# Final RMS norm and output store: reciprocal root placed in PSUM with an SBUF copy, and the output scaling divided between the Vector and GpSimd engines

A Trainium2 kernel in raw Bass, reviewed for correctness before it was run.

## The reference

~~~python
import jax, jax.numpy as jnp
from jax import lax
import numpy as np
D_MODEL = 2048
BATCH = 1
SEQ = 256
DEPTH = 1
PLE_DIM = 256
MIX_WIDTH = D_MODEL
HG_KEY = 128
HG_VAL = 128
HG_WIDTH = MIX_WIDTH // 2
HG_HEADS = HG_WIDTH // HG_KEY
ATT_HEAD_DIM = 128
ATT_WIDTH = MIX_WIDTH - HG_WIDTH
ATT_HEADS = ATT_WIDTH // ATT_HEAD_DIM
DILATED_BRANCHES = ((128, 1), (512, 4), (2048, 16))
ATT_BLOCK = 128
CHUNK = 64
D_FF = 5632
CONV_WIDTH = 3
EPS = 1e-6
IN_SIZES = (HG_WIDTH, HG_WIDTH, HG_WIDTH, HG_WIDTH, ATT_WIDTH, ATT_WIDTH, ATT_WIDTH)
IN_COLS = sum(IN_SIZES)
def rms_norm(x, w):
    x32 = x.astype(jnp.float32)
    y = x32 * lax.rsqrt(jnp.mean(x32 * x32, axis=-1, keepdims=True) + EPS)
    return (y * w.astype(jnp.float32)).astype(x.dtype)
def hgrn2_mixer(q_raw, f_raw, i_raw, g_raw, lb, norm_w):
    B, S, _ = q_raw.shape
    f32 = jnp.float32
    q = jax.nn.silu(q_raw.astype(f32)).reshape(B, S, HG_HEADS, HG_KEY)
    lbh = lb.astype(f32).reshape(HG_HEADS, HG_KEY)
    f = lbh + (1.0 - lbh) * jax.nn.sigmoid(f_raw.astype(f32).reshape(B, S, HG_HEADS, HG_KEY))
    k = 1.0 - f
    logf = jnp.log(f)
    v = i_raw.astype(f32).reshape(B, S, HG_HEADS, HG_VAL)
    n_chunks = S // CHUNK
    def to_chunks(t):
        return t.reshape(B, n_chunks, CHUNK, HG_HEADS, t.shape[-1]).transpose(1, 0, 3, 2, 4)
    qc, kc, vc = to_chunks(q), to_chunks(k), to_chunks(v)
    bc = jnp.cumsum(to_chunks(logf), axis=3)
    causal = jnp.tril(jnp.ones((CHUNK, CHUNK), dtype=bool))
    def step(state, xs):
        qt, kt, vt, bt = xs
        inter = jnp.einsum('bhck,bhkv->bhcv', qt * jnp.exp(bt), state)
        rel = bt[:, :, :, None, :] - bt[:, :, None, :, :]
        decay = jnp.exp(jnp.where(causal[:, :, None], rel, -jnp.inf))
        scores = jnp.einsum('bhtk,bhsk,bhtsk->bhts', qt, kt, decay)
        intra = jnp.einsum('bhts,bhsv->bhtv', scores, vt)
        b_last = bt[:, :, -1, :]
        new_state = jnp.exp(b_last)[..., None] * state + jnp.einsum(
            'bhsk,bhsv->bhkv', kt * jnp.exp(b_last[:, :, None, :] - bt), vt)
        return new_state, inter + intra
    s0 = jnp.zeros((B, HG_HEADS, HG_KEY, HG_VAL), f32)
    _, oc = lax.scan(step, s0, (qc, kc, vc, bc))
    o = oc.transpose(1, 0, 3, 2, 4).reshape(B, S, HG_HEADS, HG_VAL)
    o = o * lax.rsqrt(jnp.mean(o * o, axis=-1, keepdims=True) + EPS)
    o = o.reshape(B, S, HG_WIDTH) * norm_w.astype(f32) * jax.nn.silu(g_raw.astype(f32))
    return o.astype(q_raw.dtype)
def dilated_branch(q, k, v, window, dilation):
    B, Sp, H, E = q.shape
    span = window // dilation
    nb = Sp // dilation // ATT_BLOCK
    def to_blocks(t):
        return t.reshape(B, nb, ATT_BLOCK, dilation, H, E).transpose(0, 3, 4, 1, 2, 5)
    def with_prev(t):
        prev = jnp.pad(t[:, :, :, :-1], ((0, 0), (0, 0), (0, 0), (1, 0), (0, 0), (0, 0)))
        return jnp.concatenate([prev, t], axis=4)
    qb = to_blocks(q)
    kw, vw = with_prev(to_blocks(k)), with_prev(to_blocks(v))
    s = jnp.einsum('brhnqe,brhnke->brhnqk', qb, kw) * (E ** -0.5)
    qi = jnp.arange(ATT_BLOCK)[:, None]
    kj = jnp.arange(2 * ATT_BLOCK)[None, :]
    dist = ATT_BLOCK + qi - kj
    blk = jnp.arange(nb)[:, None, None]
    valid = (dist >= 0) & (dist <= span) & ((blk > 0) | (kj >= ATT_BLOCK)[None])
    s = jnp.where(valid, s, -jnp.inf)
    lse = jax.nn.logsumexp(s, axis=-1)
    o = jnp.einsum('brhnqk,brhnke->brhnqe', jnp.exp(s - lse[..., None]), vw)
    o = o.transpose(0, 3, 4, 1, 2, 5).reshape(B, Sp, H, E)
    lse = lse.transpose(0, 3, 4, 1, 2).reshape(B, Sp, H)
    return o, lse
def dilated_attention_mixer(q_raw, k_raw, v_raw):
    B, S, _ = q_raw.shape
    unit = ATT_BLOCK * max(d for _, d in DILATED_BRANCHES)
    Sp = -(-S // unit) * unit
    def prep(t):
        t = t.astype(jnp.float32).reshape(B, S, ATT_HEADS, ATT_HEAD_DIM)
        return jnp.pad(t, ((0, 0), (0, Sp - S), (0, 0), (0, 0)))
    q, k, v = prep(q_raw), prep(k_raw), prep(v_raw)
    branches = [dilated_branch(q, k, v, w, d) for w, d in DILATED_BRANCHES]
    outs = jnp.stack([o for o, _ in branches])
    lses = jnp.stack([l for _, l in branches])
    wts = jax.nn.softmax(lses, axis=0)
    o = jnp.einsum('nbsh,nbshe->bshe', wts, outs)[:, :S]
    return o.reshape(B, S, ATT_WIDTH).astype(q_raw.dtype)
def conv_gated_mlp(u, w_up, conv_w, conv_b, w_down):
    S = u.shape[1]
    up = u @ w_up
    pad = jnp.pad(up, ((0, 0), (CONV_WIDTH - 1, 0), (0, 0)))
    up = conv_b + sum(pad[:, j:j + S] * conv_w[j] for j in range(CONV_WIDTH))
    gate, val = jnp.split(up, 2, axis=-1)
    return (jax.nn.gelu(gate, approximate=True) * val) @ w_down
def first_inputs(seed: int = 0) -> dict:
    key = jax.random.key(seed)
    ks = jax.random.split(key, 20)
    f32 = jnp.float32
    def nrm(k, shape, scale):
        return jax.random.normal(k, shape, f32) * scale
    def gain(k, shape):
        return 1.0 + 0.05 * jax.random.normal(k, shape, f32)
    L = DEPTH
    return {
        'x': nrm(ks[0], (BATCH, SEQ, D_MODEL), 1.0),
        'p': nrm(ks[1], (DEPTH, BATCH, SEQ, PLE_DIM), 1.0),
        'ln_mix_pre': gain(ks[2], (L, D_MODEL)),
        'w_in': nrm(ks[3], (L, D_MODEL, IN_COLS), D_MODEL ** -0.5),
        'lb_logits': nrm(ks[4], (L, HG_WIDTH), 0.1),
        'hgrn_norm': gain(ks[5], (L, HG_WIDTH)),
        'w_out': nrm(ks[6], (L, MIX_WIDTH, D_MODEL), MIX_WIDTH ** -0.5),
        'ln_mix_post': gain(ks[7], (L, D_MODEL)),
        'ln_ffn_pre': gain(ks[8], (L, D_MODEL)),
        'w_up': nrm(ks[9], (L, D_MODEL, 2 * D_FF), D_MODEL ** -0.5),
        'conv_w': nrm(ks[10], (L, CONV_WIDTH, 2 * D_FF), CONV_WIDTH ** -0.5),
        'conv_b': nrm(ks[11], (L, 2 * D_FF), 0.02),
        'w_down': nrm(ks[12], (L, D_FF, D_MODEL), D_FF ** -0.5),
        'ln_ffn_post': gain(ks[13], (L, D_MODEL)),
        'w_pe': nrm(ks[14], (L, PLE_DIM, D_MODEL), PLE_DIM ** -0.5),
        'w_pg': nrm(ks[15], (L, D_MODEL, D_MODEL), D_MODEL ** -0.5),
    }
def first_block(x, p, ln_mix_pre, w_in, lb_logits, hgrn_norm, w_out, ln_mix_post,
              ln_ffn_pre, w_up, conv_w, conv_b, w_down, ln_ffn_post, w_pe, w_pg):
    lb_all = jnp.cumsum(jax.nn.softmax(lb_logits.astype(jnp.float32), axis=0), axis=0)
    lb_all = lb_all - lb_all[0]
    split_at = [int(c) for c in np.cumsum(IN_SIZES)[:-1]]
    h = x
    for l in range(DEPTH):
        u = rms_norm(h, ln_mix_pre[l])
        hq, hf, hi, hg, aq, ak, av = jnp.split(u @ w_in[l], split_at, axis=-1)
        o_rec = hgrn2_mixer(hq, hf, hi, hg, lb_all[l], hgrn_norm[l])
        o_att = dilated_attention_mixer(aq, ak, av)
        mixed = jnp.concatenate([o_rec, o_att], axis=-1) @ w_out[l]
        h = h + rms_norm(mixed, ln_mix_post[l])
        y = conv_gated_mlp(rms_norm(h, ln_ffn_pre[l]), w_up[l], conv_w[l], conv_b[l], w_down[l])
        h = h + rms_norm(y, ln_ffn_post[l])
        h = h + (p[l] @ w_pe[l]) * jax.nn.sigmoid(h @ w_pg[l])
    return h
MEM_LEN = 256
HEAD_DIM = 128
N_CONV_GROUPS = 4
CONV_W = N_CONV_GROUPS * HEAD_DIM
CONV_K = 31
N_FOX_HEADS = 8
FOX_W = N_FOX_HEADS * HEAD_DIM
N_MEM_HEADS = 4
MEM_W = N_MEM_HEADS * HEAD_DIM
MIX_W = CONV_W + FOX_W + MEM_W
Q_BLOCK = 128
FORGET_BIAS_INIT = 2.0
SPLITS = (
    CONV_W,
    2 * CONV_W,
    3 * CONV_W,
    3 * CONV_W + FOX_W,
    3 * CONV_W + 2 * FOX_W,
    3 * CONV_W + 3 * FOX_W,
    3 * CONV_W + 3 * FOX_W + N_FOX_HEADS,
    3 * CONV_W + 4 * FOX_W + N_FOX_HEADS,
    3 * CONV_W + 4 * FOX_W + N_FOX_HEADS + MEM_W,
)
D_IN = 3 * CONV_W + 4 * FOX_W + N_FOX_HEADS + 2 * MEM_W
def rmsnorm(x, g):
    xf = x.astype(jnp.float32)
    y = xf * lax.rsqrt(jnp.mean(xf * xf, axis=-1, keepdims=True) + EPS)
    return (y * g.astype(jnp.float32)).astype(x.dtype)
def layernorm(x, g, b):
    xf = x.astype(jnp.float32)
    mu = jnp.mean(xf, axis=-1, keepdims=True)
    var = jnp.mean(jnp.square(xf - mu), axis=-1, keepdims=True)
    y = (xf - mu) * lax.rsqrt(var + EPS)
    return (y * g.astype(jnp.float32) + b.astype(jnp.float32)).astype(x.dtype)
def causal_depthwise_conv(u, w, b):
    y = lax.conv_general_dilated(
        u, w[:, None, :], window_strides=(1,), padding=[(CONV_K - 1, 0)],
        dimension_numbers=('NWC', 'WIO', 'NWC'), feature_group_count=u.shape[-1])
    return y + b
def fox_attention(q, k, v, logf):
    B, S, H, Dh = q.shape
    nb = S // Q_BLOCK
    cT = jnp.cumsum(logf, axis=1).transpose(0, 2, 1)
    qb = q.reshape(B, nb, Q_BLOCK, H, Dh).transpose(1, 0, 2, 3, 4)
    cb = cT.reshape(B, H, nb, Q_BLOCK).transpose(2, 0, 1, 3)
    k_pos = jnp.arange(S)
    scale = Dh ** -0.5
    def block(args):
        i, qi, ci = args
        s = jnp.einsum('bqhd,bkhd->bhqk', qi, k).astype(jnp.float32) * scale
        bias = ci[..., :, None] - cT[..., None, :]
        q_pos = i * Q_BLOCK + jnp.arange(Q_BLOCK)
        mask = k_pos[None, :] <= q_pos[:, None]
        s = jnp.where(mask, s + bias, -jnp.inf)
        p = jax.nn.softmax(s, axis=-1).astype(v.dtype)
        return jnp.einsum('bhqk,bkhd->bqhd', p, v)
    out = lax.map(block, (jnp.arange(nb), qb, cb))
    return out.transpose(1, 0, 2, 3, 4).reshape(B, S, H * Dh)
def memory_attention(q, mk, mv):
    B, S, H, Dh = q.shape
    s = jnp.einsum('bshd,bmhd->bhsm', q, mk).astype(jnp.float32) * (Dh ** -0.5)
    p = jax.nn.softmax(s, axis=-1).astype(mv.dtype)
    return jnp.einsum('bhsm,bmhd->bshd', p, mv).reshape(B, S, H * Dh)
def second_inputs(seed: int = 0) -> dict:
    key = jax.random.key(seed)
    ks = jax.random.split(key, 16)
    n = jax.random.normal
    f32 = jnp.float32
    return {
        "x": n(ks[0], (BATCH, SEQ, D_MODEL), f32),
        "mem": n(ks[1], (BATCH, MEM_LEN, D_MODEL), f32),
        "norm_g": 1.0 + 0.05 * n(ks[2], (DEPTH, D_MODEL), f32),
        "mem_norm_g": 1.0 + 0.05 * n(ks[3], (DEPTH, D_MODEL), f32),
        "w_in": n(ks[4], (DEPTH, D_MODEL, D_IN), f32) * D_MODEL ** -0.5,
        "b_f": FORGET_BIAS_INIT + 0.1 * n(ks[5], (DEPTH, N_FOX_HEADS), f32),
        "conv_w": n(ks[6], (DEPTH, CONV_K, CONV_W), f32) * CONV_K ** -0.5,
        "conv_b": 0.02 * n(ks[7], (DEPTH, CONV_W), f32),
        "conv_ln_g": 1.0 + 0.05 * n(ks[8], (DEPTH, CONV_W), f32),
        "conv_ln_b": 0.02 * n(ks[9], (DEPTH, CONV_W), f32),
        "w_conv_pw": n(ks[10], (DEPTH, CONV_W, CONV_W), f32) * CONV_W ** -0.5,
        "w_mem_kv": n(ks[11], (DEPTH, D_MODEL, 2 * MEM_W), f32) * D_MODEL ** -0.5,
        "w_out": n(ks[12], (DEPTH, MIX_W, D_MODEL), f32) * MIX_W ** -0.5,
        "final_g": 1.0 + 0.05 * n(ks[13], (D_MODEL,), f32),
    }
def second_block(x, mem, norm_g, mem_norm_g, w_in, b_f, conv_w, conv_b, conv_ln_g,
              conv_ln_b, w_conv_pw, w_mem_kv, w_out, final_g):
    B, S, _ = x.shape
    for l in range(DEPTH):
        h = rmsnorm(x, norm_g[l])
        proj = h @ w_in[l]
        (cv_a, cv_b, cv_gate, fq, fk, fv, f_logit, fox_gate,
         mq, mem_gate) = jnp.split(proj, SPLITS, axis=-1)
        u = cv_a * jax.nn.sigmoid(cv_b)
        u = causal_depthwise_conv(u, conv_w[l], conv_b[l])
        u = jax.nn.silu(layernorm(u, conv_ln_g[l], conv_ln_b[l]))
        y_conv = (u @ w_conv_pw[l]) * jax.nn.silu(cv_gate)
        logf = jax.nn.log_sigmoid(f_logit.astype(jnp.float32) + b_f[l].astype(jnp.float32))
        shp = (B, S, N_FOX_HEADS, HEAD_DIM)
        y_fox = fox_attention(fq.reshape(shp), fk.reshape(shp), fv.reshape(shp), logf)
        y_fox = y_fox * jax.nn.silu(fox_gate)
        mkv = rmsnorm(mem, mem_norm_g[l]) @ w_mem_kv[l]
        mk, mv = jnp.split(mkv, 2, axis=-1)
        mshp = (B, mem.shape[1], N_MEM_HEADS, HEAD_DIM)
        y_mem = memory_attention(mq.reshape(B, S, N_MEM_HEADS, HEAD_DIM),
                                 mk.reshape(mshp), mv.reshape(mshp))
        y_mem = y_mem * jax.nn.silu(mem_gate)
        y = jnp.concatenate([y_conv, y_fox, y_mem], axis=-1)
        x = x + y @ w_out[l]
    return rmsnorm(x, final_g)
def setup_inputs(seed=0):
    out = dict(first_inputs(seed))
    for name, value in second_inputs(seed + 1).items():
        if name != "x":
            out[name + "_2"] = value
    return out
def reference(
    x, p, ln_mix_pre, w_in, lb_logits, hgrn_norm, w_out, ln_mix_post, ln_ffn_pre, w_up, conv_w,
    conv_b, w_down, ln_ffn_post, w_pe, w_pg, mem_2, norm_g_2, mem_norm_g_2, w_in_2, b_f_2,
    conv_w_2, conv_b_2, conv_ln_g_2, conv_ln_b_2, w_conv_pw_2, w_mem_kv_2, w_out_2, final_g_2,
):
    x = first_block(
        x, p, ln_mix_pre, w_in, lb_logits, hgrn_norm, w_out, ln_mix_post, ln_ffn_pre, w_up,
        conv_w, conv_b, w_down, ln_ffn_post, w_pe, w_pg,
    )
    return second_block(
        x, mem_2, norm_g_2, mem_norm_g_2, w_in_2, b_f_2, conv_w_2, conv_b_2, conv_ln_g_2,
        conv_ln_b_2, w_conv_pw_2, w_mem_kv_2, w_out_2, final_g_2,
    )
_drawn_inputs = setup_inputs
def setup_inputs(seed=0):
    import zlib
    import numpy as np
    out = dict(_drawn_inputs(seed))
    spreads = {}
    factors = {'conv_b': 3.489,
     'mem_2': 3.391,
     'norm_g_2': 4.972,
     'mem_norm_g_2': 8.0,
     'b_f_2': 64.0,
     'conv_b_2': 39.043,
     'conv_ln_g_2': 42.152,
     'conv_ln_b_2': 171.871,
     'w_mem_kv_2': 3.228}
    for name, (base, spread) in spreads.items():
        noise = np.random.default_rng([zlib.crc32(name.encode()), seed]).standard_normal(out[name].shape)
        drawn = base * np.exp(spread * noise) if base else spread * noise
        out[name] = __import__('jax').numpy.asarray(drawn.astype(out[name].dtype))
    for name, factor in factors.items():
        out[name] = (out[name] * factor).astype(out[name].dtype)
    return out
~~~

## The kernel before

This version passed the check below.

Parts that the change does not touch are left out, as marked.

~~~python
from contextlib import ExitStack
import numpy as np
import concourse.bass as bass
from concourse import mybir
F32 = mybir.dt.float32
F32R = mybir.dt.float32r
BF16 = mybir.dt.bfloat16
U8 = mybir.dt.uint8
ALU = mybir.AluOpType
ACT = mybir.ActivationFunctionType
AX_X = mybir.AxisListType.X
P = 128
T = 256
D = 2048
KT = D // P
HEADS = 8
MEM_HEADS = 4
GROUPS = 4
TAPS = 31
FF = 5632
FT = FF // P
DOWN_CELLS = 11
BW = KT * P
NS = 4
EPS = 1e-6
SCALE = float(P) ** -0.5
LEVELS = 8
PARTS = 3
FOX_ROWS = 2 * PARTS * HEADS
QUARTERS = 4
WARM = 11
MASKED = -1e30
G_MIX, U_MIX = 0, 0
G_OUT, U_OUT = 60, 60
G_FILL, U_FILL = 76, 76
G_UP, U_UP = 80, 80
G_DOWN, U_DOWN = 168, 168
G_PE = 232
G_AHEAD = 238
G_PG, U_PG = 234, 184
G_CONV, U_CONV = 250, 200
G_FOX, U_FOX = 258, 208
G_MEM, U_MEM = 290, 240
G_CG, U_CG = 298, 248
G_PW = 302
G_OUT2, U_OUT2 = 303, 252
N_BLOCKS = 319
V = {}
# ... lines 49 to 57 left out
N_VEC = _vector_columns()
# ... lines 59 to 71 left out
def build(nc, a, out):
    with ExitStack() as ctx:
        def sem(name):
            return ctx.enter_context(nc.semaphore(name))
# ... lines 76 to 116 left out
        KB = 1024
# ... lines 118 to 194 left out
        fkT = work2("fkT", [P, T])
        fvT = work2("fvT", [P, T])
        fgx = work2("fgx", [P, T])
        fge = work2("fge", [P, T])
        fvtok = work2("fvtok", [P, 2, P])
        fs = work2("fs", [P, 4 * P])
        fpT = work2("fpT", [P, 4 * P])
        both_rows = work2("both_rows", [2 * FOX_ROWS, FOX_ROWS])
        fo = work2("fo", [P, T])
        zf = work2("zf", [FOX_ROWS, T])
        z1 = work2("z1", [FOX_ROWS, T])
        z2 = work2("z2", [FOX_ROWS, T])
        one8 = work2("one8", [FOX_ROWS, T])
        fox_rows = work2("fox_rows", [FOX_ROWS, 2 * HEADS + 2 + PARTS])
        cc = work2("cc", [FOX_ROWS, T])
        cpos = work2("cpos", [FOX_ROWS, T // 2])[:, :].bitcast(BF16)
        cneg = work2("cneg", [FOX_ROWS, T // 2])[:, :].bitcast(BF16)
        cpart = [work2(f"cpart{n}", [FOX_ROWS, T // 2])[:, :].bitcast(BF16) for n in range(2)]
        sq4 = work2("sq4", [P, 2, T])
        sq3 = sq4[:, 0, :]
        y_parts = (slice(0, 4), slice(4, 8), slice(8, 10), slice(10, 12), slice(12, 14), slice(14, 16))
        out_parts = (slice(0, 2), slice(2, 4), slice(4, 8), slice(8, 12), slice(12, 14), slice(14, 16))
        h4 = over("h4", a_at, 0, [P, KT, T])
        o_out = over("o_out", a_at, 16 * KB, [P, KT, T])
        assert at[0] <= nc.sbuf_top, at[0] - nc.sbuf_top
        ps = ctx.enter_context(nc.psum_tensor("ps", [P, 2, 2 * T], F32))
        ps_lev = ctx.enter_context(nc.psum_tensor("ps_lev", [P, 2, 2, T], F32))
        ps_sc = ctx.enter_context(nc.psum_tensor("ps_sc", [P, 2 * T], F32))
        ps_t = ctx.enter_context(nc.psum_tensor("ps_t", [P, 2 * T], F32))
        bank_a = ctx.enter_context(nc.psum_tensor("bank_a", [P, 2 * T], F32))
        ps_a, ps_cross = bank_a[:, 0:T], bank_a[:, T:T + P]
        bank_b = ctx.enter_context(nc.psum_tensor("bank_b", [P, 2 * T], F32))
        ps_b = bank_b[:, 0:T]
        wide_banks = [ps_lev[:, b, :, :].rearrange("p a b -> p (a b)") for b in range(2)]
        first_outputs = [ps_lev[:, 0, 0, :], ps_lev[:, 1, 0, :], ps_b]
        gate_banks = [wide_banks[1], ps[:, 0, :], ps[:, 1, :], wide_banks[1]]
        out_banks = [ps[:, 0, :], ps[:, 1, :], wide_banks[0], ps[:, 1, :]]
        whole_outputs = [ps_lev[:, 0, 0, :], ps_lev[:, 1, 0, :], ps_sc[:, 0:T], ps_t[:, 0:T]]
        pair_banks = [*wide_banks, ps_sc[:, :], ps_t[:, :], bank_b[:, :], ps[:, 0, :], ps[:, 1, :]]
        S = {}
        def s(name):
            if name not in S:
                S[name] = sem(name)
            return S[name]
        once = {name: (kind, n + 1) for kind, names in (
            ("summed", ("x_summed", "mixed_summed", "h1_summed", "mem_summed", "y_summed", "h3_summed", "uc_summed",
                        "usq_summed", "h4_summed")),
            ("mean_square", ("uc_ms",)),
            ("normed", ("x_norm", "mixed_norm", "h1_norm", "mem_norm", "y_norm", "h3_norm", "uc_norm", "h4_norm")),
            ("squares_added", ("mem_sum", "uc_sum", "usq_sum")),
            ("vector_made", ("x_halved", "h1_halved", "wfg_ready", "z_abs", "usq_ready", "cs_ready")),
            ("scalar_made", ("wfg_split", "z_exp", "z_ln", "cl_sig", "h4_last_sq")),
        ) for n, name in enumerate(names)}
        def event(name):
            kind, n = once[name]
            return s(kind), n
        steps = {name: (kind, n * count) for kind, count, names in (
            ("square_added", KT, ("mixed_acc", "y_acc", "h3_acc", "h4_acc")),
            ("gain_put", KT, ("mixed_gain", "y_gain", "h4_gain")),
            ("residual_made", QUARTERS, ("h1_made", "h2_made")),
            ("tile_high", KT, ("xs_mem_hi", "xs_u_hi")),
            ("quarter_squared", QUARTERS, ("x_squared", "h1_sq")),
        ) for n, name in enumerate(names)}
        def step(name, n):
            kind, before = steps[name]
            return s(kind), n + before
        w_landed = [sem(f"w_landed{i}") for i in range(NS)]
        w_hi, w_lo, w_used = sem("w_hi"), sem("w_lo"), sem("w_used")
        part_made, small_ready, out_free = sem("part_made"), sem("small_ready"), sem("out_free")
        vector_step, scalar_step, pool_step = sem("vector_step"), sem("scalar_step"), sem("pool_step")
        def wait(eng, name, n):
            if not (isinstance(n, int) and n == 0):
                eng.wait_ge(s(name), n)
# ... lines 268 to 276 left out
        FIRST = 3
# ... lines 278 to 296 left out
        def _(sp):
            def load(g, source, slot):
                if not (isinstance(g, int) and g < NS):
                    sp.wait_ge(w_used, g - (NS - 1))
                width = source.shape[-1]
                sp.dma_start(stage[:, slot, 0:width], source).then_inc(w_landed[slot], 16)
            def load_run(start, count, source):
                n = count // NS
# ... lines 305 to 309 left out
            def constant(dst, name, done="consts_in"):
                full = tuple(slice(None) for _ in dst.shape)
                sp.dma_start(dst[full], a[name]).then_inc(s(done), 16)
            for c in range(QUARTERS):
                part = cells_of(c)
                for g in range(2):
                    sp.dma_start(stage[:, g, part], a["w_a"][g][:, part]).then_inc(first_landed(g, c)[0], 16)
            load(2, a["w_a"][2], 2)
            load(3, a["w_a"][3], 3)
            sp.dma_start(vec[:, :], a["vec"]).then_inc(s("consts_in"), 16)
            for dst, name in ((ident, "ident"), (ones, "ones"), (mult, "mult"), (bias_att, "bias_att"),
                              (lmask_in, "lmask"), (bfox, "bfox")):
# ... lines 322 to 328 left out
            load_run(G_OUT, NS, a["w_a"][G_OUT:G_OUT + NS])
            sp.wait_ge(s("mix_done"), HEADS)
            for c in range(2 * QUARTERS):
                load(G_OUT + NS + c, a["w_a"][G_OUT + NS + c], (G_OUT + NS + c) % NS)
                if c >= QUARTERS:
                    part = x_part(c - QUARTERS)
                    sp.dma_start(x_in[:, part], a["xT"][:, part]).then_inc(s("x_back"), 16)
            load_run(G_OUT + 3 * NS, G_UP - G_OUT - 3 * NS, a["w_a"][G_OUT + 3 * NS:G_UP])
            load_run(G_UP, NS, a["w_a"][G_UP:G_UP + NS])
            sp.dma_start(mem_again[:, :, :], a["memT"]).then_inc(s("mem_back"), 16)
            load_run(G_UP + NS, G_DOWN - G_UP - NS, a["w_a"][G_UP + NS:G_DOWN])
            load_run(G_DOWN, 4, a["w_down"][0:4])
            sp.wait_ge(w_used, G_DOWN)
            sp.dma_start(p_raw[:, :, :], a["pT"]).then_inc(s("p_in"), 16)
            load_run(G_DOWN + 4, G_PE - G_DOWN - 4, a["w_down"][4:])
            for j in range(G_AHEAD - G_PE):
                load(G_PE + j, a["w_b"][j], (G_PE + j) % NS)
            sp.wait_ge(w_hi, G_PG + 1)
            sp.dma_start(ahead[:, :], a["w_b"][G_AHEAD - G_PE]).then_inc(w_landed[G_AHEAD % NS], 16)
            load_run(G_AHEAD + 1, G_CONV + 3 - G_AHEAD, a["w_b"][G_AHEAD + 1 - G_PE:])
            sp.wait_ge(s("h3_ready"), KT)
            sp.dma_start(bias_fox, a["bias_fox"]).then_inc(s("fox_in"), 16)
            sp.dma_start(wfg[:, :, :], a["wfg"]).then_inc(s("fox_in"), 16)
            sp.dma_start(fox_rows[:, :], a["fox_rows"]).then_inc(s("fox_in"), 16)
            load_run(G_CONV + 4, N_BLOCKS - G_CONV - 4, a["w_b"][G_CONV + 4 - G_PE:])
            for n, part in enumerate(out_parts):
                sp.wait_ge(s("o_ready"), n + 1)
                sp.dma_start(out[:, part, :], o_out[:, part, :]).then_inc(s("out_done"), 16)
            sp.wait_ge(s("out_done"), len(out_parts) * 16)
        @block.scalar
        def _(act):
            chain = Chain(act, scalar_step)
            link = chain.link
            def ahead_hi():
                act.wait_ge(w_landed[G_AHEAD % NS], 16 * (G_AHEAD // NS + 1))
                act.wait_ge(w_used, G_AHEAD - NS + 1)
                act.activation(whi[:, G_AHEAD % NS, :], ahead[:, :], ACT.Copy).then_inc(w_hi, 1)
            def hi(start, i, per, j, cells=KT):
                slot = (start + j) % NS
                act.wait_ge(w_landed[slot], i * (16 * per // NS) + 16 * ((start + j) // NS + 1))
                act.activation(whi[:, slot, 0:cells * P], stage[:, slot, 0:cells * P], ACT.Copy).then_inc(w_hi, 1)
            def evac(u, b, ahead=0, bank=None):
                act.wait_ge(w_used, u + ahead + 1)
                act.wait_ge(out_free, u + 1)
                act.activation(small[:, b, :], (ps[:, b, :] if bank is None else bank)[:, T:2 * T], ACT.Copy).then_inc(small_ready, 1)
            def inverse_root(t, waits, done):
                act.wait_ge(*waits)
                link(act.activation(t, t, ACT.Ln))
                act.activation(t, t, ACT.Exp, scale=-0.5).then_inc(done, 1)
            def ln_ahead():
                act.preload_act_table(ACT.Ln)
            def norm(t, name, sums):
                act.wait_ge(*event(name + "_summed"))
                link(act.activation(t, sums, ACT.Ln, scale=1.0 / D, bias=eps[:, 0:1]))
                act.activation(t, t, ACT.Exp, scale=-0.5).then_inc(event(name + "_norm")[0], 1)
            def split_hi(dst, src, done, scale=1.0):
                act.activation(dst, src, ACT.Copy, scale=scale).then_inc(step(done, 0)[0] if done in steps else s(done), 1)
            for n in range(KT // 2):
                act.dma_start(x_in[:, x_pair(n)], a["x_turned"][:, x_pair(n)]).then_inc(s(x_done(n)), 16)
# ... lines 388 to 390 left out
            for c in range(QUARTERS):
                if c == 0:
                    await_x(act, 0)
                await_x(act, 2 * c + 1)
                act.activation(squares[:, quarter(c), :], h[:, quarter(c), :], ACT.Square).then_inc(step("x_squared", 0)[0], 1)
                act.wait_ge(s("xg"), (c + 1) * KT // QUARTERS)
                act.activation(act_a[:, quarter(c), 0:T], xg[:, quarter(c), :], ACT.Copy).then_inc(s("xs_x_hi"), 1)
# ... lines 398 to 407 left out
            def attention_out(n):
                wait(act, "att_out", n + 1)
                act.activation(xs_mix[:, bass.ds(HEADS + n, 1), 0:T], ps_b.unsqueeze(1), ACT.Copy).then_inc(s("att_hi"), 1)
            def recurrence_out(n):
                wait(act, "o_done", 2 * n + 2)
                act.activation(xs_mix[:, bass.ds(n, 1), 0:T], osb[:, :].unsqueeze(1), ACT.Copy).then_inc(s("o_hi"), 1)
            def tanh(e, x, lin, done, i, scale=1.0):
                wait(act, lin, i + 1)
                act.activation(e[:, :], x[:, :], ACT.Tanh, scale=scale).then_inc(s(done), 1)
            def turned(dst, ready, done, i):
                wait(act, ready, i + 1)
                act.activation(dst[:, :, :], ps_t[:, 0:T].rearrange("p (a b) -> p a b", a=2), ACT.Copy).then_inc(s(done), 1)
            def attention_exp(i):
                wait(act, "att_max", i + 1)
                act.activation(sm[:, 0:P], sm[:, 0:P], ACT.Exp, bias=cols[:, 2:3]).then_inc(s("att_exp"), 1)
                act.activation(sm[:, P:3 * P], sm[:, P:3 * P], ACT.Exp, bias=cols[:, 3:4]).then_inc(s("att_exp"), 1)
            def cross(i):
                wait(act, "lev_ready", i * 5 + 5)
                act.activation(sT[:, P:2 * P], ps_cross, ACT.Copy).then_inc(s("cross_ready"), 1)
            def recurrence_squared(i):
                wait(act, "hg_out", i + 1)
                act.activation(osq[:, :], ps_a, ACT.Square).then_inc(s("osq_ready"), 1)
            def first_head():
                tanh(ef, hfx, "hf_lin", "hf_tanh", 0, scale=0.5)
# ... lines 432 to 646 left out
            def split_h3(k):
                act.wait_ge(s("h3_ready"), k + 1)
                act.activation(act_a[:, bass.ds(k, 1), 0:T], h[:, bass.ds(k, 1), :], ACT.Copy,
                               scale=column("norm_g_2", k)).then_inc(s("xs_n_hi"), 1)
            def gate_blocks(i, first=False):
                for j in range(4):
# ... lines 653 to 667 left out
            for n in range(GROUPS):
# ... lines 669 to 676 left out
                if n == GROUPS - 1:
                    act.wait_ge(*event("z_abs"))
                    act.activation(z1[:, :], z1[:, :], ACT.Exp, scale=-1.0).then_inc(event("z_exp")[0], 1)
                    act.wait_ge(*event("z_exp"))
                    act.activation(z1[:, :], z1[:, :], ACT.Ln, bias=1.0).then_inc(event("z_ln")[0], 1)
                act.wait_ge(s("cv_lin"), n + 1)
                act.activation(ce[:, :], cx[:, 1, :], ACT.Tanh, scale=0.5).then_inc(s("cv_sig"), 1)
                if n == 0:
                    hi(G_CONV, 0, 0, 4)
                    act.wait_ge(s("fox_in"), 3 * 16)
                    act.activation(wfg_hi, wfg[:, :, :], ACT.Copy).then_inc(event("wfg_split")[0], 1)
            def fox_turned(n):
                wait(act, "fp_turned", n + 1)
                act.activation(fpT[:, 0:3 * P], ps_t[:, 0:3 * P], ACT.Copy).then_inc(s("fpT_ready"), 1)
            def fox_out(n):
                wait(act, "fo_done", n + 1)
                act.activation(xs_y[:, bass.ds(GROUPS + n, 1), 0:T], fo[:, :].unsqueeze(1), ACT.Copy).then_inc(s("fo_hi"), 1)
            def tap_column(tap, k):
                return vec[:, bass.ds(V["taps"] + k * TAPS + tap, 1)]
            def first_taps():
                act.wait_ge(s("u_ready"), GROUPS)
                for k in range(GROUPS):
                    act.activation(uc[:, k, :], upad[:, k, 0:T], ACT.Identity, scale=tap_column(0, k),
                                   bias=column("conv_b_2", k)).then_inc(s("product_made"), 1)
            def tap_products(i, j):
                made = (sg_c, usq)[j % 2]
                if not (isinstance(i, int) and j <= 2):
                    act.wait_ge(s("product_added"), i * 8 + 2 * (j - 2))
                for k in range(GROUPS):
                    act.activation(made[:, k:k + 1, :], upad[:, k:k + 1, bass.ds(4 * i + j, T)], ACT.Copy,
                                   scale=tap_column(4 * i + j, k)).then_inc(s("product_made"), 1)
            def fox_head(i, before=None):
                u = U_FOX + 4 * i
# ... lines 710 to 732 left out
                wait(act, "fg_lin", i + 1)
                act.activation(fge[:, :], fgx[:, :], ACT.Tanh, scale=0.5).then_inc(s("fg_tanh"), 1)
                wait(act, "fv_turned", i + 1)
                act.activation(fvtok[:, :, :], ps_b.rearrange("p (a b) -> p a b", a=2), ACT.Copy).then_inc(s("fvtok_ready"), 1)
                wait(act, "fox_max", i + 1)
                act.activation(fs[:, 0:P], fs[:, 0:P], ACT.Exp, bias=cols[:, 10:11], accum_out=cols[:, 12:13]).then_inc(s("fox_exp"), 1)
                act.activation(fs[:, P:3 * P], fs[:, P:3 * P], ACT.Exp, bias=cols[:, 11:12], accum_out=cols[:, 13:14]).then_inc(s("fox_exp"), 1)
                if before is not None:
                    tap_products(before, 6)
# ... lines 742 to 750 left out
            for n in range(MEM_HEADS):
# ... lines 752 to 764 left out
                act.wait_ge(s("mg_lin"), n + 1)
                act.activation(fge[:, :], fgx[:, :], ACT.Tanh, scale=0.5).then_inc(s("mg_tanh"), 1)
                act.wait_ge(s("mv_turned"), n + 1)
                act.activation(fvtok[:, :, :], ps_b.rearrange("p (a b) -> p a b", a=2), ACT.Copy).then_inc(s("mvtok_ready"), 1)
            act.wait_ge(s("cl_ready"), GROUPS)
            act.activation(usq[:, :, :], uc[:, :, :], ACT.Tanh, scale=0.5).then_inc(event("cl_sig")[0], 1)
            for k in range(GROUPS):
                evac(U_CG + k, k % 2, G_CG - U_CG)
# ... lines 773 to 776 left out
                    act.wait_ge(*event("cs_ready"))
                    act.activation(xs_cv[:, :, 0:T], uc[:, :, :], ACT.Copy).then_inc(s("xs_cv_hi"), 1)
                if k == 2:
                    memory_out(MEM_HEADS - 1)
                act.wait_ge(s("cg_lin"), k + 1)
                act.activation(usq[:, k, :], sg_c[:, k, :], ACT.Tanh, scale=0.5).then_inc(s("cg_sig"), 1)
            for k in range(GROUPS):
                act.wait_ge(s("yc_ready"), k + 1)
                split_hi(xs_y[:, k, 0:T], usq[:, k, :], "xs_yc_hi")
            hi(G_PW, 0, 0, 3)
            ln_ahead()
            with act.Fori(0, 3) as i:
                for j in range(4):
                    evac(U_OUT2 + 4 * i + j, j % 2, G_OUT2 - U_OUT2)
                    hi(G_OUT2, i, 4, j + 3)
            for j in range(3):
                evac(U_OUT2 + 12 + j, j % 2, G_OUT2 - U_OUT2)
                if j < 1:
                    hi(G_OUT2, 0, 0, 12 + j + 3)
            act.wait_ge(w_used, N_BLOCKS)
            act.activation(sq4[:, 1, :], ps[:, 1, 0:T], ACT.Square).then_inc(event("h4_last_sq")[0], 1)
            norm(rstd[:, :], "h4", ps_a)
        @block.vector
        def _(dve):
            chain = Chain(dve, vector_step)
            link = chain.link
            def lo(start, i, per, j, cells=KT):
                dve.wait_ge(w_hi, i * per + (start + j + 1))
                slot = (start + j) % NS
                part = slice(0, cells * P)
                dve.tensor_tensor(wlo[:, slot, part], stage[:, slot, part], whi[:, slot, part].bitcast(F32),
                                  ALU.subtract).then_inc(w_lo, 1)
            def ahead_lo():
                dve.wait_ge(w_hi, G_AHEAD + 1)
                dve.tensor_tensor(wlo[:, G_AHEAD % NS, :], ahead[:, :], whi[:, G_AHEAD % NS, :].bitcast(F32),
                                  ALU.subtract).then_inc(w_lo, 1)
            def add(u, b, dst=None, bank=None):
                dve.wait_ge(small_ready, u + 1)
                dve.tensor_tensor(tmp[:, b, :] if dst is None else dst, (ps[:, b, :] if bank is None else bank)[:, 0:T], small[:, b, :],
                                  ALU.add).then_inc(out_free, 1)
            def scaled(u, b, dst, done, by=None, factor=None):
                dve.wait_ge(out_free, u + 3)
                by = rstd[:, :] if by is None else by
                if factor is None:
                    dve.tensor_tensor(dst, tmp[:, b, :], by, ALU.mult).then_inc(s(done), 1)
                else:
                    dve.scalar_tensor_tensor(out=dst, in0=tmp[:, b, :], scalar=factor, in1=by,
# ... lines 824 to 835 left out
            def quarters_added(t, ready):
                for c in range(1, QUARTERS):
                    dve.wait_ge(*step(ready, c + 1))
                    link(dve.tensor_tensor(t[:, quarter(0), :], t[:, quarter(0), :], t[:, quarter(c), :], ALU.add))
            def quarter_halved(t, done):
                link(dve.tensor_tensor(t[:, 0:2, :], t[:, 0:2, :], t[:, 2:4, :], ALU.add))
                dve.tensor_tensor(acc[:, :], t[:, 0, :], t[:, 1, :], ALU.add).then_inc(event(done)[0], 1)
            def split_x(c):
                dve.wait_ge(s("xg"), (c + 1) * KT // QUARTERS)
# ... lines 845 to 871 left out
            def mem_lo(tiles):
                for k in tiles:
                    dve.wait_ge(*step("xs_mem_hi", k + 1))
                    dve.scalar_tensor_tensor(out=xs_mem[:, k, T:2 * T], in0=mem_raw[:, k, :],
                                             scalar=column("mem_norm_g_2", k), in1=xs_mem[:, k, 0:T].bitcast(F32),
# ... lines 877 to 881 left out
            def recurrence_variance(n):
                wait(dve, "o_summed", n + 1)
                dve.tensor_scalar(var[:, :], ps_a, 1.0 / P, EPS, ALU.mult, ALU.add).then_inc(s("var_ready"), 1)
            def recurrence_gated(n):
                recurrence_gain(n)
# ... lines 887 to 945 left out
            def first_head():
                u = U_MIX
                dve.tensor_tensor(hfx[:, :], first_outputs[0], rstd[:, :], ALU.mult).then_inc(s("hf_lin"), 1)
                dve.scalar_tensor_tensor(out=hqx[:, :], in0=first_outputs[1], scalar=0.5, in1=rstd[:, :],
                                         op0=ALU.mult, op1=ALU.mult).then_inc(s("hq_lin"), 1)
                dve.tensor_tensor(iT[:, :], first_outputs[2], rstd[:, :], ALU.mult).then_inc(s("i_ready"), 1)
                decay_made(0)
                dve.wait_ge(s("hq_lin"), 1)
# ... lines 954 to 1246 left out
            for n in range(GROUPS):
# ... lines 1248 to 1264 left out
                if n == 1:
                    dve.wait_ge(*event("wfg_split"))
                    dve.tensor_tensor(wfg_lo, wfg[:, :, :], wfg_hi.bitcast(F32),
                                      ALU.subtract).then_inc(event("wfg_ready")[0], 1)
# ... lines 1269 to 1274 left out
            def forget_gate():
                dve.wait_ge(*event("z_ln"))
                link(dve.tensor_tensor(z2[:, :], zf[:, :], z1[:, :], ALU.subtract))
                link(dve.tensor_tensor_scan(cc[:, :], one8[:, :], z2[:, :], 0.0, ALU.mult, ALU.add))
# ... lines 1279 to 1373 left out
            for k in range(GROUPS):
                dve.tensor_scalar(uc[:, k, :], uc[:, k, :], column("conv_ln_g", k), column("conv_ln_b", k),
                                  ALU.mult, ALU.add).then_inc(s("cl_ready"), 1)
            dve.wait_ge(*event("cl_sig"))
            dve.scalar_tensor_tensor(out=uc[:, :, :], in0=usq[:, :, :], scalar=1.0, in1=uc[:, :, :],
                                     op0=ALU.add, op1=ALU.mult).then_inc(event("cs_ready")[0], 1)
# ... lines 1380 to 1400 left out
                    dve.wait_ge(s("xs_yc_hi"), k)
                    dve.tensor_tensor(xs_y[:, k - 1, T:2 * T], usq[:, k - 1, :], xs_y[:, k - 1, 0:T].bitcast(F32),
                                      ALU.subtract).then_inc(s("xs_yc"), 1)
            lo(G_PW, 0, 0, 3)
            def out2(i, j, ahead):
                u = U_OUT2 + 4 * i + j
                add(u, j % 2)
                if ahead:
                    lo(G_OUT2, i, 4, j + 3)
                dve.wait_ge(out_free, u + 3)
                k = 4 * i + j
                dve.tensor_tensor(h4[:, bass.ds(k, 1), :], tmp[:, j % 2:j % 2 + 1, :], h[:, bass.ds(k, 1), :],
                                  ALU.add).then_inc(s("h4_ready"), 1)
            with dve.Fori(0, 3) as i:
                for j in range(4):
                    out2(i, j, True)
            for j in range(3):
                out2(3, j, j < 1)
            dve.wait_ge(*event("h4_norm"))
            dve.wait_ge(*step("h4_gain", KT - 1))
            for part in out_parts[:-1]:
                by = rstd[:, :].unsqueeze(1).to_broadcast([P, part.stop - part.start, T])
                dve.tensor_tensor(o_out[:, part, :], h4[:, part, :], by, ALU.mult).then_inc(s("o_ready"), 1)
            link(dve.tensor_tensor(o_out[:, KT - 2, :], h4[:, KT - 2, :], rstd[:, :], ALU.mult))
            dve.scalar_tensor_tensor(out=o_out[:, KT - 1, :], in0=ps[:, 1, 0:T], scalar=column("final_g", KT - 1),
                                     in1=rstd[:, :], op0=ALU.mult, op1=ALU.mult).then_inc(s("o_ready"), 1)
        @block.gpsimd
        def _(pool):
            chain = Chain(pool, pool_step)
            link = chain.link
            def decays(i):
                wait(pool, "fk_ready", i + 1)
                wait(pool, "q_ready", i + 1)
                wait(pool, "lev_ready", i * 5)
                for L in range(LEVELS):
                    m = 2 ** L
                    keys, queries = lev_in[:, L, 0:P], lev_in[:, L, P:T]
                    if L < LEVELS - 1:
                        k0, s0, q1, p1 = key_half(kk[:, :], m), key_half(sfx[:, :], m), query_half(qq[:, :], m), query_half(pfx[:, :], m)
                        keys, queries = by_tile(keys, 0, m, m), queries.rearrange("p (c b m) -> p c b m", c=2, m=m)
                        first_total, second_total = by_tile(pfx[:, :], m - 1, P + 1, m, 0), by_tile(pfx[:, :], 2 * m - 1, P + 1 - 2 * m, m, 0)
                    else:
                        k0, s0, q1, p1 = kk[:, 0:P], sfx[:, 0:P], qq[:, P:T], pfx[:, P:T]
                    link(pool.tensor_tensor(queries, q1, p1, ALU.mult))
                    if L == 0:
                        both = ones[:, :].unsqueeze(1).to_broadcast([P, 2, P])
                        link(pool.tensor_tensor(sfx[:, :].rearrange("p (a b) -> p a b", a=2), both, both, ALU.mult))
# ... lines 1448 to 1457 left out
            def squares_and_gain(count, tile, sq, ready, done, gain):
                link(pool.memset(acc[:, :], 0.0))
                total = acc[:, :].unsqueeze(1)
                with pool.Fori(0, count) as i:
                    chain.enter(i, 1)
                    ready(i)
                    link(pool.tensor_tensor(sq, tile(i), tile(i), ALU.mult))
                    pool.tensor_tensor(total, total, sq, ALU.add).then_inc(step(done + "_acc", 0)[0], 1)
                    if gain is not None:
                        g = column(gain, i).unsqueeze(2).to_broadcast([P, 1, T])
                        pool.tensor_tensor(tile(i), tile(i), g, ALU.mult).then_inc(step(done + "_gain", 0)[0], 1)
                    pool.wait_ge(*step(done + "_acc", i + 1))
                    chain.leave(count)
            squares_and_gain(KT, lambda i: mixed[:, bass.ds(i, 1), :], sq1[:, :].unsqueeze(1),
                             lambda i: pool.wait_ge(out_free, U_OUT + i + 3), "mixed", "ln_mix_post")
            pool.wait_ge(*event("h1_norm"))
            def token_norm(i, first=False):
                for q in range(4):
# ... lines 1476 to 1478 left out
                    src = first_up[:, q, :] if first and q < 2 else tmp[:, q % 2, :]
                    pool.tensor_tensor(upb[:, q % 2, 2:T + 2], src, rstd[:, :], ALU.mult).then_inc(s("up_ready"), 1)
            def memory_square(k):
                tile = mem_again[:, bass.ds(k, 1), :]
# ... lines 1483 to 1497 left out
            for k in range(HEADS):
                pool.tensor_tensor(mkv[:, k, :], mkv[:, k, :], acc[:, :], ALU.mult).then_inc(s("mkv_ready"), 1)
            pool.wait_ge(s("mkv_ready"), HEADS)
            squares_and_gain(KT - 1, lambda i: y[:, bass.ds(i, 1), :], sq2[:, :].unsqueeze(1),
                             lambda i: pool.wait_ge(out_free, U_DOWN + i + 3), "y", "ln_ffn_post")
            pool.wait_ge(*step("y_acc", KT))
            pool.tensor_tensor(y[:, KT - 1, :], y[:, KT - 1, :], column("ln_ffn_post", KT - 1).to_broadcast([P, T]),
                               ALU.mult).then_inc(step("y_gain", 0)[0], 1)
            pool.wait_ge(*event("y_norm"))
            squares_and_gain(KT, lambda i: h[:, bass.ds(i, 1), :], sq3.unsqueeze(1),
                             lambda i: pool.wait_ge(s("h3_ready"), i + 1), "h3", None)
            def add_tap(i, j):
                made = (sg_c, usq)[j % 2]
                for half in range(2):
                    pair = slice(2 * half, 2 * half + 2)
                    pool.wait_ge(s("product_made"), i * 16 + 4 * j + 2 * half + 2)
                    if not (isinstance(i, int) and j == 1):
                        pool.wait_ge(s("product_added"), i * 8 + 2 * (j - 1) + half - 1)
                    pool.tensor_tensor(uc[:, pair, :], uc[:, pair, :], made[:, pair, :], ALU.add).then_inc(s("product_added"), 1)
            add_tap(0, 1)
            add_tap(0, 2)
            with pool.Fori(0, HEADS - 1) as n:
                for j in range(3, 7):
                    add_tap(n, j)
            pool.wait_ge(s("product_added"), 2 * (TAPS - 1))
            link(pool.tensor_tensor(sg_c[:, 0:2, :], uc[:, 0:2, :], uc[:, 2:4, :], ALU.add))
            pool.tensor_tensor(sg_c[:, 2, :], sg_c[:, 0, :], sg_c[:, 1, :], ALU.add).then_inc(event("uc_sum")[0], 1)
            pool.wait_ge(*event("usq_ready"))
            link(pool.tensor_tensor(usq[:, 0:2, :], usq[:, 0:2, :], usq[:, 2:4, :], ALU.add))
            pool.tensor_tensor(usq[:, 0, :], usq[:, 0, :], usq[:, 1, :], ALU.add).then_inc(event("usq_sum")[0], 1)
            pool.wait_ge(*event("h3_norm"))
            squares_and_gain(KT - 1, lambda i: h4[:, bass.ds(i, 1), :], sq4[:, 0:1, :],
                             lambda i: pool.wait_ge(s("h4_ready"), i + 1), "h4", "final_g")
        @block.tensor
        def _(pe):
            def product(slot, c, act, bank, start, stop):
                dst = ps[:, bank, :] if isinstance(bank, int) else bank
                pe.matmul(dst, whi[:, slot, c * P:(c + 1) * P], act, start=start, stop=False)
                return pe.matmul(dst[:, T:2 * T], wlo[:, slot, c * P:(c + 1) * P], act[:, 0:T],
                                 start=False, stop=stop)
            def cells(slot, bank, xs, order, opens=True, closes=True, ready=None):
                for n, c in enumerate(order):
                    if ready is not None:
                        ready(c)
                    ins = product(slot, c, xs[:, c, :], bank, opens and n == 0, closes and n == len(order) - 1)
                return ins
            def await_block(start, i, per, j, u):
                pe.wait_ge(w_lo, i * per + (start + j + 1))
                pe.wait_ge(out_free, u + 1)
            def whole(start, i, per, j, u, bank, xs, order=tuple(range(KT)), ready=None):
                await_block(start, i, per, j, u)
                cells((start + j) % NS, bank, xs, order, ready=ready).then_inc(w_used, 1)
            def column_sums(dst, srcs, waits, done):
                for n, src in enumerate(srcs):
                    pe.wait_ge(*waits(n))
# ... lines 1553 to 1568 left out
            def recurrence_summed(n):
                wait(pe, "gained", n + 1)
                pe.matmul(ps_a, ones[:, :], osq[:, :], start=True, stop=True).then_inc(s("o_summed"), 1)
            def attention_turned(n):
                wait(pe, "p_ready", 2 * n + 2)
# ... lines 1574 to 1576 left out
            def attention_out(n):
                wait(pe, "pT_ready", n + 1)
                weighted(ps_b, avtok, pT).then_inc(s("att_out"), 1)
            def levels(i, which):
                for n in which:
# ... lines 1582 to 1613 left out
            def recurrence_weighted(i):
                wait(pe, "lev_used", (i + 1) * LEVELS)
                wait(pe, "cross_ready", i + 1)
                weighted(ps_a, vtok, sT).then_inc(s("hg_out"), 1)
            def last_block(start, i, u, b):
                await_block(start, i, 8, 6, u + 6)
# ... lines 1620 to 1936 left out
def kernel(**inputs):
# ... lines 1938 to 1967 left out
    wfg = np.ascontiguousarray(np.tile(fl.reshape(KT, P, HEADS).transpose(1, 0, 2), 2 * PARTS))
    bfox = np.tile(get["b_f_2"].reshape(HEADS), 2 * PARTS).reshape(FOX_ROWS, 1)
# ... lines 1970 to 2006 left out
    for name, x in arrays.items():
        sent[f"in_{name}"] = np.ascontiguousarray(x)
        drams[name] = nc.dram_tensor(f"in_{name}", x.shape, mybir.dt.from_np(x.dtype), kind="ExternalInput").ap()
    out = nc.dram_tensor("out", (P, KT, T), F32, kind="ExternalOutput").ap()
# ... lines 2011 to 2015 left out
~~~

## The change

The tail of the kernel scales sixteen output tiles by the final norm's reciprocal root and stores them. The change shares that scaling: the Vector engine takes tiles 0 to 10, 14 and 15, and GpSimd takes tiles 11 to 13. The Scalar engine writes the root first to PSUM (`ps_b`), which the Vector engine multiplies by, and then to SBUF (`acc`) for GpSimd, which cannot read PSUM, and for the last tile, whose other input is already in PSUM. The sync engine stores the GpSimd tiles as a separate DMA before the last part.

~~~diff
--- before.py
+++ after.py
@@ -212,9 +212,10 @@
         cpart = [work2(f"cpart{n}", [FOX_ROWS, T // 2])[:, :].bitcast(BF16) for n in range(2)]
         sq4 = work2("sq4", [P, 2, T])
         sq3 = sq4[:, 0, :]
         y_parts = (slice(0, 4), slice(4, 8), slice(8, 10), slice(10, 12), slice(12, 14), slice(14, 16))
-        out_parts = (slice(0, 2), slice(2, 4), slice(4, 8), slice(8, 12), slice(12, 14), slice(14, 16))
+        out_parts = (slice(0, 2), slice(2, 4), slice(4, 8), slice(8, 11), slice(14, 16))
+        pool_part = slice(11, 14)
         h4 = over("h4", a_at, 0, [P, KT, T])
         o_out = over("o_out", a_at, 16 * KB, [P, KT, T])
         assert at[0] <= nc.sbuf_top, at[0] - nc.sbuf_top
         ps = ctx.enter_context(nc.psum_tensor("ps", [P, 2, 2 * T], F32))
@@ -242,9 +243,9 @@
             ("mean_square", ("uc_ms",)),
             ("normed", ("x_norm", "mixed_norm", "h1_norm", "mem_norm", "y_norm", "h3_norm", "uc_norm", "h4_norm")),
             ("squares_added", ("mem_sum", "uc_sum", "usq_sum")),
             ("vector_made", ("x_halved", "h1_halved", "wfg_ready", "z_abs", "usq_ready", "cs_ready")),
-            ("scalar_made", ("wfg_split", "z_exp", "z_ln", "cl_sig", "h4_last_sq")),
+            ("scalar_made", ("wfg_split", "z_exp", "z_ln", "cl_sig", "h4_last_sq", "h4_norm_copy")),
         ) for n, name in enumerate(names)}
         def event(name):
             kind, n = once[name]
             return s(kind), n
@@ -351,11 +352,14 @@
             sp.dma_start(wfg[:, :, :], a["wfg"]).then_inc(s("fox_in"), 16)
             sp.dma_start(fox_rows[:, :], a["fox_rows"]).then_inc(s("fox_in"), 16)
             load_run(G_CONV + 4, N_BLOCKS - G_CONV - 4, a["w_b"][G_CONV + 4 - G_PE:])
             for n, part in enumerate(out_parts):
+                if part is out_parts[-1]:
+                    sp.wait_ge(s("pool_scaled"), pool_part.stop - pool_part.start)
+                    sp.dma_start(out[:, pool_part, :], o_out[:, pool_part, :]).then_inc(s("out_done"), 16)
                 sp.wait_ge(s("o_ready"), n + 1)
                 sp.dma_start(out[:, part, :], o_out[:, part, :]).then_inc(s("out_done"), 16)
-            sp.wait_ge(s("out_done"), len(out_parts) * 16)
+            sp.wait_ge(s("out_done"), (len(out_parts) + 1) * 16)
         @block.scalar
         def _(act):
             chain = Chain(act, scalar_step)
             link = chain.link
@@ -794,9 +798,12 @@
                 if j < 1:
                     hi(G_OUT2, 0, 0, 12 + j + 3)
             act.wait_ge(w_used, N_BLOCKS)
             act.activation(sq4[:, 1, :], ps[:, 1, 0:T], ACT.Square).then_inc(event("h4_last_sq")[0], 1)
-            norm(rstd[:, :], "h4", ps_a)
+            act.wait_ge(*event("h4_summed"))
+            link(act.activation(rstd[:, :], ps_a, ACT.Ln, scale=1.0 / D, bias=eps[:, 0:1]))
+            act.activation(ps_b, rstd[:, :], ACT.Exp, scale=-0.5).then_inc(event("h4_norm")[0], 1)
+            act.activation(acc[:, :], rstd[:, :], ACT.Exp, scale=-0.5).then_inc(event("h4_norm_copy")[0], 1)
         @block.vector
         def _(dve):
             chain = Chain(dve, vector_step)
             link = chain.link
@@ -1418,13 +1425,14 @@
                 out2(3, j, j < 1)
             dve.wait_ge(*event("h4_norm"))
             dve.wait_ge(*step("h4_gain", KT - 1))
             for part in out_parts[:-1]:
-                by = rstd[:, :].unsqueeze(1).to_broadcast([P, part.stop - part.start, T])
+                by = ps_b.unsqueeze(1).to_broadcast([P, part.stop - part.start, T])
                 dve.tensor_tensor(o_out[:, part, :], h4[:, part, :], by, ALU.mult).then_inc(s("o_ready"), 1)
-            link(dve.tensor_tensor(o_out[:, KT - 2, :], h4[:, KT - 2, :], rstd[:, :], ALU.mult))
+            link(dve.tensor_tensor(o_out[:, KT - 2, :], h4[:, KT - 2, :], ps_b, ALU.mult))
+            dve.wait_ge(*event("h4_norm_copy"))
             dve.scalar_tensor_tensor(out=o_out[:, KT - 1, :], in0=ps[:, 1, 0:T], scalar=column("final_g", KT - 1),
-                                     in1=rstd[:, :], op0=ALU.mult, op1=ALU.mult).then_inc(s("o_ready"), 1)
+                                     in1=acc[:, :], op0=ALU.mult, op1=ALU.mult).then_inc(s("o_ready"), 1)
         @block.gpsimd
         def _(pool):
             chain = Chain(pool, pool_step)
             link = chain.link
@@ -1527,8 +1535,12 @@
             pool.tensor_tensor(usq[:, 0, :], usq[:, 0, :], usq[:, 1, :], ALU.add).then_inc(event("usq_sum")[0], 1)
             pool.wait_ge(*event("h3_norm"))
             squares_and_gain(KT - 1, lambda i: h4[:, bass.ds(i, 1), :], sq4[:, 0:1, :],
                              lambda i: pool.wait_ge(s("h4_ready"), i + 1), "h4", "final_g")
+            pool.wait_ge(*event("h4_norm_copy"))
+            pool.wait_ge(*step("h4_gain", KT - 1))
+            for k in range(KT)[pool_part]:
+                pool.tensor_tensor(o_out[:, k, :], h4[:, k, :], acc[:, :], ALU.mult).then_inc(s("pool_scaled"), 1)
         @block.tensor
         def _(pe):
             def product(slot, c, act, bank, start, stop):
                 dst = ps[:, bank, :] if isinstance(bank, int) else bank
~~~

## The check

The check is the build for the chip, then a run in the instruction-level simulator with its race detector on. The run must end, and the outputs must be finite and agree with the reference within bounds. The ways it can end:

A. it passes
B. a data race: two accesses to the same memory (SBUF, PSUM or DRAM) that nothing orders, a PSUM bank conflict among them
C. a semaphore race: a wait that different increments can meet, or an increment or clear that is not ordered with a wait and can change what the wait sees
D. deadlock or hang: instructions wait on each other for ever, whether the build finds the cycle, the simulator stops, or the run times out
E. NaN or inf turns up in an output or on the way
F. wrong values: finite, but they differ from the reference by more than the check allows
G. a read of memory that was never written or still holds another tile's data, or an access out of bounds
H. the build refuses the kernel: no space, an operand or instruction that the hardware rules do not allow, or a check of the builder such as low-precision accumulation
I. the chip stops the program with an error

## The review, before the run

**`acc`, used again as the copy of the root.** This is the riskiest reuse. GpSimd accumulates the `h4` squares in `acc`, and PE reads it for the column sums. ACT overwrites it only after `act.wait_ge(*event("h4_summed"))`, which PE raises after reading it. GpSimd's last accumulate is awaited inside its own loop by `pool.wait_ge(*step(done + "_acc", i + 1))`. The new readers, GpSimd and the last DVE instruction, both wait for `h4_norm_copy`. Nothing writes `acc` afterwards. Its shape suits: `mkv[:, k, :]` is already multiplied by `acc[:, :]` at width 256.

**`ps_b`.** It is the first half of `bank_b`. The visible late users are the fox and memory heads, such as the ACT read of `ps_b` into `fvtok`. Their results feed `xs_y`, hence the last projection, `w_used`, the sums and `h4_summed`, so ACT's write comes after them. The column sums are in `ps_a`, a different bank. DVE reads `ps_b` only after `h4_norm`, which is attached to the instruction that writes it. ACT's second Exp touches SBUF only, so it cannot collide with DVE in that bank.

**Operand rules.** The PSUM page of the Trainium skill allows a VectorE instruction one PSUM tensor input. The broadcast multiplies take `h4` from SBUF and `ps_b` from PSUM. The last instruction takes `ps[:, 1, 0:T]` from PSUM and `acc` from SBUF, so it complies. GpSimd reads `h4` and `acc` and writes `o_out`, all in SBUF. ACT writes fp32 to PSUM, which is legal.

**`rstd`.** It now stays at the logarithm. Ln is linked before both Exps, and both final scaling paths were moved to `ps_b` or `acc`. No final reader of `rstd` remains in the changed code.

**Semaphore counts.**
- `scalar_made`: `h4_norm_copy` is the sixth name. ACT raises it after `h4_last_sq` in program order, so a wait for 6 has one meaning.
- `normed`: `h4_norm` is still 8 and is raised once, by the `ps_b` Exp.
- `h4_gain`: the base is 32 and the loop raises it 15 times. GpSimd and DVE both wait for 47, which covers tiles 0 to 14. GpSimd's wait on its own increments also orders its reads of `h4` after its own writes.
- `o_ready`: four slices in `out_parts[:-1]` plus the last make 5. SP waits for 1 to 5.
- `pool_scaled`: three increments, from `range(KT)[pool_part]`, which is 11, 12, 13; SP waits for 3.
- `out_done`: five parts plus the GpSimd part make six DMAs, 96, and the final wait is `(len(out_parts) + 1) * 16`, 96.

**Coverage.** The parts 0:2, 2:4, 4:8, 8:11, 11:14 and 14:16 cover all sixteen tiles without overlap. Tile 14 is multiplied alone and linked before the last `o_ready`. Tile 15 comes from PSUM with `final_g` applied there. No tile is stored unwritten.

**`o_out` over the old activation area.** A second engine now writes there. GpSimd starts after `h4_norm_copy`, which follows PE's last sum and therefore the earlier projections that used the overlaid memory. GpSimd and DVE write disjoint tiles.

**Deadlock.** ACT depends on PE's sum. DVE and GpSimd depend on ACT, and SP on both. Neither new wait feeds back into ACT or PE.

**Numerics.** Both copies are the same Exp of the same logarithm. The products are otherwise unchanged.

**Least trust.** `pool_scaled` is one more hardware semaphore in a kernel that groups events, perhaps to save them; the omitted lines prevent an exact count. Next is any late use of `bank_b` in the omitted PE code, though it would precede the sum in PE order.

A 0.90, B 0.03, C 0.01, D 0.01, E 0.005, F 0.015, G 0.01, H 0.015, I 0.005

Forecast: A

## The result

The version passed the check. It also gave the right result on a Trainium2 chip.

## An earlier try

An earlier version of this change was refused by the build:

~~~text
AssertionError: scalar_tensor_tensor: in0 and in1 cannot both be in PSUM; an instruction reads at most one non-scalar input from PSUM (copy one to SBUF first)
  line 2022, in kernel: build(nc, drams, out)
  line 806, in build: @block.vector
  line 1432, in _: dve.scalar_tensor_tensor(out=o_out[:, KT - 1, :], in0=ps[:, 1, 0:T], scalar=column("final_g", KT - 1),
~~~

From that version to this one:

~~~diff
--- before.py
+++ after.py
@@ -1423,20 +1423,21 @@
                     out2(i, j, True)
             for j in range(3):
                 out2(3, j, j < 1)
             dve.wait_ge(*event("h4_norm"))
             dve.wait_ge(*step("h4_gain", KT - 1))
             for part in out_parts[:-1]:
                 by = ps_b.unsqueeze(1).to_broadcast([P, part.stop - part.start, T])
                 dve.tensor_tensor(o_out[:, part, :], h4[:, part, :], by, ALU.mult).then_inc(s("o_ready"), 1)
             link(dve.tensor_tensor(o_out[:, KT - 2, :], h4[:, KT - 2, :], ps_b, ALU.mult))
+            dve.wait_ge(*event("h4_norm_copy"))
             dve.scalar_tensor_tensor(out=o_out[:, KT - 1, :], in0=ps[:, 1, 0:T], scalar=column("final_g", KT - 1),
-                                     in1=ps_b, op0=ALU.mult, op1=ALU.mult).then_inc(s("o_ready"), 1)
+                                     in1=acc[:, :], op0=ALU.mult, op1=ALU.mult).then_inc(s("o_ready"), 1)
         @block.gpsimd
         def _(pool):
             chain = Chain(pool, pool_step)
             link = chain.link
             def decays(i):
                 wait(pool, "fk_ready", i + 1)
                 wait(pool, "q_ready", i + 1)
                 wait(pool, "lev_ready", i * 5)
                 for L in range(LEVELS):
~~~

## Which parts matter

Each of these was run through the same check:

- the change without its part at lines 355 to 357 (from `sp.wait_ge(s("o_ready"), n + 1)`) of the kernel before: produced NaN or inf ("output 0 (1, 256, 2048): relative error nan (under 2e-2 is asked for); farthest at (0, 0, 1408): nan for -0.21959173679351807; 98304 of 524288 elements are not finite")
- the change without its part at lines 798 to 798 (from `norm(rstd[:, :], "h4", ps_a)`) of the kernel before: deadlocked ("DeadlockException: Deadlock detected! / simulate(): machine quiescent with 6 timeline(s) still parked — deadlock: /   core 0 I-4513: parked on SemWait { wait: SyncWait { sync_type: semaphore, id: 179, ant_name: Some("scalar_made"), wait_mode: sem_ge_imm, wait_value: Some(6), wait_reg: None }, receive_overhead_ns: 7 }")
- the change without its part at lines 1422 to 1426 (from `by = rstd[:, :].unsqueeze(1).to_broadcast([P, part.stop - part.start, `) of the kernel before: gave wrong values ("output 0 (1, 256, 2048): relative error 5.358e+02 (under 2e-2 is asked for); farthest at (0, 110, 53): -3131.064208984375 for -4.282121181488037")

## Why

The change holds because both forms of the root are written behind one gate, each reader waits for the form it reads, and every count matches.

**Two forms of the root.** ACT waits with `act.wait_ge(*event("h4_summed"))`, puts the logarithm in `rstd` under `link`, then runs two Exps that both read `rstd`. The first writes `ps_b` and raises `h4_norm`. The second writes `acc` and raises `h4_norm_copy`. Neither writes in place; a first Exp that overwrote `rstd` would have fed the second an already converted value (not run).

The run without the Vector part shows what a reader left on `rstd` gets: finite output, relative error 5.358e+02. The ratio at its farthest element, 3131.06 over 4.28, is about 731. With L the logarithm, multiplying by L instead of exp(-L/2) gives the ratio L·exp(L/2), which is 731 near L = 8.8. So the logarithm was used as the scale.

**`acc` taken over from the squares.** GpSimd waits out each accumulate in its loop with `pool.wait_ge(*step(done + "_acc", i + 1))`, and ACT writes `acc` only after the sums are signalled. The new readers wait with `wait_ge(*event("h4_norm_copy"))`. A reader that waited only for `h4_norm` could have read `acc` before the second Exp wrote it (not run).

**`scalar_made` reaching 6.** `h4_norm_copy` is the sixth name of that kind. Without the ACT part, the old `norm` call still raises `h4_norm` but nothing supplies the sixth increment. DVE goes through its `h4_norm` wait and stops at its `h4_norm_copy` wait; GpSimd stops at the same event, and SP, behind both, cannot finish. The message shows this wait: `wait_value: Some(6)` on `scalar_made`.

**The last Vector instruction.** Its `in0` is `ps[:, 1, 0:T]`, in PSUM. The earlier try used `in1=ps_b`, also in PSUM, and the build refused it. This version uses `in1=acc[:, :]` and adds the wait that the new source needs.

**Stores.** The five parts and `pool_part` cover 0 to 10, 14 and 15, and 11 to 13. Without the SP part, the final wait falls back to five stores, so the kernel ends with tiles 11 to 13 unstored. That is 3 × 128 × 256 = 98304 elements, the reported count, and the named column 1408 is 11 × 128. In the full change, six stores raise `out_done` to 96, the value awaited.

**GpSimd's reads of `h4`.** `h4_gain` starts at 32 and the loop adds 15; the wait for 47 covers tiles 11 to 13 after their gain.

**Not settled.** No run removed a single wait, or the GpSimd part alone; by the code, the latter would leave SP waiting for three `pool_scaled` increments. Most of PE's code is left out, so the order of its last reads of `acc` and of the memory under `o_out`, and of its last writes to `bank_b`, rests on the clean run with the race detector, not on printed lines.

## On a chip

The stated result is that this version was also right on a Trainium2 chip, so correctness there does not rest on the simulator alone. Whether the split makes the tail faster is not shown; the SBUF page of the Trainium skill has a Vector instruction with one SBUF input, outside the two-port modes, not contending with GpSimd, and the Vector multiplies by `ps_b` have `h4` as their only SBUF input.

## The review in hindsight

The forecast was right. Three steps decided it. The operand check, "The last instruction takes `ps[:, 1, 0:T]` from PSUM and `acc` from SBUF, so it complies", is exactly the point on which the earlier try was refused. The `rstd` step, "No final reader of `rstd` remains in the changed code", is what the run without the Vector part confirms by its wrong values. The count of six names for `scalar_made` is the one whose missing increment deadlocked.

The store coverage and the total of 96 were also counted with numbers, and the coverage agrees with the 98304 elements left unstored when the SP part is taken out. The place given least trust, the extra `pool_scaled` semaphore, was harmless: the build accepted it. Some steps rested on code not printed: that PE raises `h4_summed` after it has read `acc`, and that it is by then done with `bank_b` and with the memory under `o_out`. The clean run supports them.

## What to carry to other kernels

When a value is moved to another buffer or held in two forms, list every reader and check that each uses a converted copy and waits for the event of that copy; one group of readers left on the old buffer gave finite wrong values here. When an operand moves to PSUM, look at the other inputs of each Vector instruction that takes it, because only one tensor input may come from PSUM. When work is split between engines, count that the pieces cover the whole output and that each new wait has its increment: a missing store gave NaN and a missing increment a deadlock.
